# A change to a kernel

A Trainium2 kernel in Tile. Each change is traced through the code before it is run; then its result is given, and at the end why.

## The inputs

From the reference program:

~~~python
D_MODEL = 1024
BATCH = 1
SEQ = 512
DEPTH = 1
N_MEM = 256
GRID_W = 64
HY_W = 512
NA_HEADS = 8
NA_HEAD_DIM = 64
NA_W = NA_HEADS * NA_HEAD_DIM
NA_WIN_ROWS = 8
NA_WIN_COLS = 16
SC_W = 512
XA_HEADS = 4
XA_HEAD_DIM = D_MODEL // XA_HEADS
D_FF = 2816
HY_ORDER = 2
HY_EMB = 33
HY_HIDDEN = 64
HY_FAST_DECAY = 0.3
HY_SLOW_DECAY = 1.5
HY_TARGET = 1e-2
N_BRANCH = 3
EPS = 1e-6
PROJ_W = 3 * HY_W + 3 * NA_W + 3 * SC_W + N_BRANCH * D_MODEL
kernel_name = "hybrid_hyena_natten_shortconv_encoder"
_drawn_inputs = setup_inputs
def setup_inputs(seed: int = 0) -> dict:
    key = jax.random.key(seed)
    ks = jax.random.split(key, 24)
    def nrm(k, shape, scale):
        return jax.random.normal(k, shape, jnp.float32) * scale
    return {
        "x": nrm(ks[0], (BATCH, SEQ, D_MODEL), 1.0),
        "mem": nrm(ks[1], (BATCH, N_MEM, D_MODEL), 1.0),
        "norm_gains": 1.0 + nrm(ks[2], (DEPTH, 6, D_MODEL), 0.05),
        "mem_norm": 1.0 + nrm(ks[3], (DEPTH, D_MODEL), 0.05),
        "w_in": nrm(ks[4], (DEPTH, D_MODEL, PROJ_W), D_MODEL ** -0.5),
        "gate_bias": nrm(ks[5], (DEPTH, N_BRANCH, D_MODEL), 0.02),
        "hy_short_w": nrm(ks[6], (DEPTH, 3, 3 * HY_W), 3 ** -0.5),
        "hy_w1": nrm(ks[7], (DEPTH, HY_EMB, HY_HIDDEN), HY_EMB ** -0.5),
        "hy_b1": nrm(ks[8], (DEPTH, HY_HIDDEN), 0.02),
        "hy_w2": nrm(ks[9], (DEPTH, HY_HIDDEN, HY_HIDDEN), HY_HIDDEN ** -0.5),
        "hy_b2": nrm(ks[10], (DEPTH, HY_HIDDEN), 0.02),
        "hy_w3": nrm(ks[11], (DEPTH, HY_HIDDEN, 2 * HY_ORDER * HY_W), 0.05 * HY_HIDDEN ** -0.5),
        "hy_freq": 1.0 + nrm(ks[12], (DEPTH, 2, HY_HIDDEN), 0.05),
        "hy_bias": nrm(ks[13], (DEPTH, HY_ORDER, HY_W), 0.1),
        "na_rpb": nrm(ks[14], (DEPTH, NA_HEADS, 2 * NA_WIN_ROWS - 1, 2 * NA_WIN_COLS - 1), 0.02),
        "sc_conv_w": nrm(ks[15], (DEPTH, 3, SC_W), 3 ** -0.5),
        "w_branch": nrm(ks[16], (DEPTH, N_BRANCH, HY_W, D_MODEL), HY_W ** -0.5),
        "w_out": nrm(ks[17], (DEPTH, D_MODEL, D_MODEL), D_MODEL ** -0.5),
        "xa_wq": nrm(ks[18], (DEPTH, D_MODEL, D_MODEL), D_MODEL ** -0.5),
        "xa_wkv": nrm(ks[19], (DEPTH, D_MODEL, 2 * D_MODEL), D_MODEL ** -0.5),
        "xa_wo": nrm(ks[20], (DEPTH, D_MODEL, D_MODEL), D_MODEL ** -0.5),
        "ffn_up": nrm(ks[21], (DEPTH, D_MODEL, 2 * D_FF), D_MODEL ** -0.5),
        "ffn_conv": nrm(ks[22], (DEPTH, 3, 2 * D_FF), 3 ** -0.5),
        "ffn_down": nrm(ks[23], (DEPTH, D_FF, D_MODEL), D_FF ** -0.5),
    }
def setup_inputs(seed=0):
    import zlib
    import numpy as np
    out = dict(_drawn_inputs(seed))
    spreads = {}
    factors = {'gate_bias': 8.0, 'hy_b1': 8.0, 'hy_b2': 8.0, 'hy_freq': 8.0, 'na_rpb': 26.761}
    for name, (base, spread) in spreads.items():
        noise = np.random.default_rng([zlib.crc32(name.encode()), seed]).standard_normal(out[name].shape)
        drawn = base * np.exp(spread * noise) if base else spread * noise
        out[name] = __import__('jax').numpy.asarray(drawn.astype(out[name].dtype))
    for name, factor in factors.items():
        out[name] = (out[name] * factor).astype(out[name].dtype)
    return out
~~~

## The kernel

This version passes the check below. Parts that the changes do not touch are left out, as marked.

~~~python
from contextlib import ExitStack
import concourse.bass as bass
from concourse import mybir
F32 = mybir.dt.float32
F32R = mybir.dt.float32r
ACT = mybir.ActivationFunctionType
ALU = mybir.AluOpType
AX = mybir.AxisListType
PSUM = bass.MemoryType.PSUM
P = 128
L = 512
D = 1024
M = 256
KD = D // P
CH = 512
FF = 2816
KF = FF // P
EPS = 1e-6
PI = 3.1415925
G0, G2, G4, GM = 0, 8, 16, 24
GB = 32
HYW = GB + 24
SCW = HYW + 36
FFW = SCW + 12
NCOL = FFW + 132
def f(ap):
    return ap.bitcast(F32)
def rev(ap):
    pat = [list(q) for q in ap.ap]
    step, n = pat[-1]
    pat[-1] = [-step, n]
    return bass.AP(ap.tensor, ap.offset + (n - 1) * step, pat)
def shaped(ap, offset, *dims):
    return bass.AP(ap.tensor, ap.offset + offset, [list(ap.ap[0])] + [list(q) for q in dims])
class Trunk:
    def __init__(self, ctx, tc, d, dump=None):
        self.ctx, self.tc, self.nc, self.d = ctx, tc, tc.nc, d
        self.dump = dump or (lambda *a: None)
        self.blocks, self.share = 0, 0
        self.base = ctx.enter_context(tc.tile_pool(name="base", bufs=1))
        self.dram = ctx.enter_context(tc.tile_pool(name="scratch", bufs=1, space=bass.MemoryType.DRAM))
        self.psum = ctx.enter_context(tc.tile_pool(name="psum", bufs=1, space=PSUM))
    def pool(self, name, **kw):
        return self.tc.tile_pool(name=name, bufs=1, reuse_waits="tile", **kw)
    def mm_bank(self):
        return self.psum.tile([P, 512], F32, tag="mm", bufs=4, name="mm")
    def aux_bank(self):
        return self.psum.tile([P, 512], F32, tag="aux", bufs=4, name="aux")
    def tmp(self, tag, shape=(P, 512), bufs=2, dtype=F32):
        return self.base.tile(list(shape), dtype, tag=tag, bufs=bufs, name=tag)
    def high(self, out, in_, scale=1.0):
        self.nc.scalar.activation(out=out, in_=in_, func=ACT.Copy, bias=0.0, scale=scale)
    def low(self, out, in_, high, eng=None):
        (eng or self.nc.vector).tensor_tensor(out=out, in0=in_, in1=f(high), op=ALU.subtract)
    def split(self, out_h, out_l, in_):
        self.high(out_h, in_)
        self.low(out_l, in_, out_h)
    def mm3(self, out, a, b, first, last):
        (ah, al), (bh, bl) = a, b
        mm = self.nc.tensor.matmul
        mm(out, ah, bh, start=first, stop=False)
        mm(out, ah, bl, start=False, stop=False)
        mm(out, al, bh, start=False, stop=last)
    def block(self, src):
        b = self.base
        raw = b.tile([P, 1024], F32, tag="wr", bufs=3, name="wr")
        self.nc.sync.dma_start(out=raw[:], in_=src)
        h = b.tile([P, 1024], F32R, tag="wh", bufs=4, name="wh")
        lo = b.tile([P, 1024], F32R, tag="wl", bufs=4, name="wl")
        self.high(h[:], raw[:])
        self.low(lo[:], raw[:], h[:], self.nc.gpsimd if self.turn() else None)
        return h, lo
    def turn(self):
        self.blocks += 1
        return self.share and self.blocks % self.share == 0
    def colvec(self, c):
        return self.cols[:, c : c + 1]
    def constants(self):
        nc, b, d = self.nc, self.base, self.d
        self.cols = b.tile([P, NCOL], F32, name="cols")
        nc.sync.dma_start(out=self.cols[:], in_=d["cols"])
        self.ident = b.tile([P, P], F32, name="ident")
        nc.sync.dma_start(out=self.ident[:], in_=d["ident"])
        self.ones = b.tile([P, P], F32, name="ones")
        nc.vector.memset(self.ones[:], 1.0)
        self.half = b.tile([P, 4], F32, name="half")
        nc.vector.memset(self.half[:], -0.5)
    def rstd(self, ssq, n, eng=None):
        nc = self.nc
        r = self.tmp("rstd", (P, 4), bufs=4)
        (eng or nc.gpsimd).tensor_scalar(out=r[:, :n], in0=ssq, scalar1=1.0 / D, scalar2=EPS, op0=ALU.mult, op1=ALU.add)
        q = self.tmp("rstq", (P, 4), bufs=4)
        nc.gpsimd.tensor_tensor(out=q[:, :n], in0=r[:, :n], in1=self.half[:, :n], op=ALU.pow)
        return q
    def norm_columns(self, pool, src, n, gcol, name, keep):
        nc = self.nc
        nt = n // P
        raws, tot = [], None
        for k in range(KD):
            raw = pool.tile([P, n], F32, tag="nc_raw", bufs=KD, name="nc_raw")
            nc.sync.dma_start(out=raw[:], in_=src[:, k, :])
            sq = pool.tile([P, n], F32, tag="nc_sq", bufs=4, name="nc_sq")
            nc.scalar.activation(out=sq[:], in_=raw[:], func=ACT.Square)
            raws.append(raw)
            if k:
                nc.vector.tensor_tensor(out=sq[:], in0=sq[:], in1=tot[:], op=ALU.add)
            tot = sq
        ps = self.aux_bank()
        for j in range(nt):
            nc.tensor.matmul(ps[:, j : j + 1], tot[:, j * P : (j + 1) * P], self.ones[:, 0:1], start=j == 0, stop=j == nt - 1)
        r = self.rstd(ps[:, :nt], nt, nc.vector)
        bc = self.aux_bank()
        dg = pool.tile([P, nt, P], F32, name="diag")
        nc.vector.tensor_tensor(out=dg[:], in0=shaped(self.ident[:], 0, [0, nt], [1, P]), in1=shaped(r[:], 0, [1, nt], [0, P]),
                                op=ALU.mult)
        nc.tensor.matmul(bc[:, :n], self.ones[:], dg[:].rearrange("p a b -> p (a b)"), start=True, stop=True)
        hs, ls = [], []
        for k in range(KD):
            t = pool.tile([P, n], F32, tag="nc_sq", bufs=4, name="nc_t")
            nc.vector.scalar_tensor_tensor(
                out=t[:], in0=raws[k][:], scalar=self.colvec(gcol + k), in1=bc[:, :n], op0=ALU.mult, op1=ALU.mult
            )
            h = keep.tile([P, n], F32R, tag=name + "h", bufs=KD, name=name + "h")
            lo = keep.tile([P, n], F32R, tag=name + "l", bufs=KD, name=name + "l")
            self.split(h[:], lo[:], t[:])
            hs.append(h)
            ls.append(lo)
        return hs, ls
    def project(self, src, x, n=L):
        h, lo = self.block(src)
        ps = self.mm_bank()
        for k in range(KD):
            c = slice(k * P, (k + 1) * P)
            self.mm3(ps[:, :n], (h[:, c], lo[:, c]), (x[0][k][:], x[1][k][:]), k == 0, k == KD - 1)
        return ps
    def conv3(self, out, ps, col):
        nc = self.nc
        w0, w1, w2 = col
        nc.scalar.activation(out=out, in_=ps, func=ACT.Copy, bias=0.0, scale=self.colvec(w1))
        nc.vector.scalar_tensor_tensor(
            out=out[:, 1:L], in0=ps[:, 0 : L - 1], scalar=self.colvec(w0), in1=out[:, 1:L], op0=ALU.mult, op1=ALU.add
        )
        nc.vector.scalar_tensor_tensor(
            out=out[:, 0 : L - 1], in0=ps[:, 1:L], scalar=self.colvec(w2), in1=out[:, 0 : L - 1], op0=ALU.mult, op1=ALU.add
        )
    def sine(self, pool, ps, rows, bcol, fcol, name):
        nc, v = self.nc, self.nc.vector
        a, t, n = (pool.tile([rows, L], F32, tag="sin" + s, bufs=1, name=name) for s in "atn")
# ... lines 149 to 159 left out
    def filter_net(self, pool, keep):
        nc, d = self.nc, self.d
        sm = pool.tile([P, 4], F32, name="hysmall")
        nc.sync.dma_start(out=sm[:], in_=d["hy_small"])
        self.small = sm
        z = pool.tile([33, L], F32, name="z")
        nc.sync.dma_start(out=z[:], in_=d["z"])
        w1 = pool.tile([33, 64], F32, name="w1")
        nc.sync.dma_start(out=w1[:], in_=d["hy_w1"])
        w2 = pool.tile([64, P], F32, name="w2")
        nc.sync.dma_start(out=w2[:], in_=d["hy_w2"])
        ps = self.aux_bank()
        nc.tensor.matmul(ps[:64, :], w1[:], z[:], start=True, stop=True)
        h1 = self.sine(pool, ps[:64, :], 64, 0, 1, "sa")
        ps = self.aux_bank()
        nc.tensor.matmul(ps[:], w2[:], h1[:], start=True, stop=True)
        h2 = self.sine(pool, ps[:], P, 2, 3, "sb")
        hs = keep.tile([P, L], F32R, name="h2s")
# ... lines 178 to 180 left out
    def filters(self, pool, hs):
        nc, d = self.nc, self.d
        mats = {}
        for n in ("cos", "sin"):
            raw = pool.tile([P, 1024], F32, tag="fraw", bufs=1, name="fraw")
            nc.sync.dma_start(out=raw[:], in_=d["hy_" + n])
            h, lo = (pool.tile([P, 4, 256], F32R, name=n + s) for s in "hl")
            self.split(h[:], lo[:], raw[:].rearrange("p (a b) -> p a b", a=4))
            mats[n] = (h, lo)
        self.kd = self.dram.tile([2, 4, P, 2, 2, 256], F32, name="kd")
        for o in range(2):
            raw = pool.tile([P, 1024], F32, tag="fraw", bufs=1, name="fraw")
            nc.sync.dma_start(out=raw[:], in_=d["hy_w3"][o])
            bias = pool.tile([1, CH], F32, tag="od", bufs=2, name="hybias")
            nc.sync.dma_start(out=bias[:], in_=d["hy_bias"][:, o, :])
            w3a = pool.tile([P, 1024], F32R, name="w3a")
            w3b = pool.tile([P, 1024], F32R, name="w3b")
# ... lines 198 to 202 left out
            for t in range(4):
                dec = pool.tile([P, CH], F32, tag="dec", bufs=2, name="dec")
                nc.sync.dma_start(out=dec[:], in_=d["decay"][:, t, :])
                part = []
                for way in range(2):
# ... lines 208 to 212 left out
                    e = pool.tile([P, CH], F32, tag="hfb%d" % way, bufs=2, name="hfb")
# ... lines 214 to 217 left out
                for n, op in (("a", ALU.add), ("b", ALU.subtract)):
                    s = pool.tile([P, CH], F32, tag="ab" + n, bufs=1, name="ab" + n)
# ... lines 220 to 222 left out
                    h = pool.tile([P, CH], F32R, tag="h" + n, bufs=4, name="h" + n)
                    lo = pool.tile([P, CH], F32R, tag="l" + n, bufs=4, name="l" + n)
                    self.split(h[:], lo[:], s[:])
                    ab[n, t] = (h[:], lo[:])
            for ft in range(2):
                kt = [pool.tile([P, 2, 2, 256], F32, tag="kt", bufs=2, name="kt") for _ in range(2)]
                for ri, (n, m) in enumerate((("a", "cos"), ("b", "sin"))):
# ... lines 230 to 237 left out
                    od = pool.tile([P, CH], F32, tag="od", bufs=2, name="od")
# ... lines 239 to 250 left out
    def hyena_consts(self, pool):
        nc, d = self.nc, self.d
        self.phi = {}
        for n in ("fp", "fm", "ip", "im"):
            raw = self.base.tile([P, 1024], F32, tag="wr", bufs=3, name="wr")
            nc.sync.dma_start(out=raw[:], in_=d["hy_" + n])
            h, lo = (pool.tile([P, 1024], F32R, name=n + s) for s in "hl")
            self.split(h[:], lo[:], raw[:])
            self.phi[n] = (h, lo)
    def hyena_project(self, pool, c, x):
        got = []
        for part in range(3):
            for i in range(2):
                blk = part * 4 + 2 * c + i
                ps = self.project(self.d["w_in"][blk], x)
                t = pool.tile([P, L], F32, tag="vx%d" % part, bufs=4, name="vx%d" % part)
                self.conv3(t[:], ps[:], [HYW + tap * 12 + blk for tap in range(3)])
                got.append(t)
        return got[0:2], got[2:4], got[4:6]
    def long_conv(self, pool, c, o, v, gate):
        nc = self.nc
        sh = pool.tile([P, 4, 256], F32R, tag="sh", bufs=1, name="sh")
        sl = pool.tile([P, 4, 256], F32R, tag="sl", bufs=1, name="sl")
        for i in range(2):
            s = pool.tile([P, 2, 256], F32, tag="sfold", bufs=2, name="sfold")
# ... lines 276 to 285 left out
        for ft in range(4):
            k = pool.tile([P, 2, 256], F32, tag="kst", bufs=5, name="kst")
# ... lines 288 to 299 left out
            a, b = (pool.tile([P, 2, 256], F32, tag="cm" + s, bufs=2, name="cm" + s) for s in "ab")
            nc.vector.tensor_tensor(out=a[:], in0=pm3, in1=k[:], op=ALU.mult)
            nc.vector.tensor_tensor(out=b[:], in0=pm3, in1=shaped(k[:], 256, [-256, 2], [1, 256]), op=ALU.mult)
            y = pool.tile([P, 2, 256], F32, tag="cy", bufs=2, name="cy")
            nc.gpsimd.tensor_tensor(out=y[:, 0, :], in0=a[:, 0, :], in1=a[:, 1, :], op=ALU.subtract)
            nc.vector.tensor_tensor(out=y[:, 1, :], in0=b[:, 0, :], in1=b[:, 1, :], op=ALU.add)
            h = pool.tile([P, 2, 256], F32R, tag="yh", bufs=4, name="yh")
            lo = pool.tile([P, 2, 256], F32R, tag="yl", bufs=4, name="yl")
# ... lines 308 to 310 left out
        for i in range(2):
# ... lines 312 to 321 left out
            ws = pool.tile([P, 256], F32, tag="ws", bufs=2, name="ws")
            self.high(ws[:], uw[:, 256:512])
            y = pool.tile([P, 512], F32, tag="yc", bufs=2, name="yc")
# ... lines 325 to 327 left out
    def short_conv(self, pool, x):
        nc = self.nc
        out = []
        for i in range(4):
            pc = self.project(self.d["w_in"][28 + i], x)
            cg = pool.tile([P, L], F32, tag="scc", bufs=1, name="scc")
            self.high(cg[:], pc[:])
            px = self.project(self.d["w_in"][32 + i], x)
            cx = pool.tile([P, L], F32, tag="scx", bufs=1, name="scx")
            nc.vector.tensor_tensor(out=cx[:], in0=px[:], in1=cg[:], op=ALU.mult)
            t = pool.tile([P, L], F32, tag="sct", bufs=1, name="sct")
            self.conv3(t[:], cx[:], [SCW + tap * 4 + i for tap in range(3)])
            pb = self.project(self.d["w_in"][24 + i], x)
            y = pool.tile([P, L], F32, tag="yc", bufs=4, name="yc")
# ... lines 342 to 344 left out
    BASES = (0, 8, 24, 32)
    def values(self, pool, x):
        nc = self.nc
        banks = [self.mm_bank() for _ in range(4)]
        for kp in range(4):
# ... lines 350 to 356 left out
        vd = self.dram.tile([8, 64, CH], F32, name="vd")
        for j in range(4):
            t = pool.tile([P, CH], F32, tag="npt", bufs=2, name="vraw")
# ... lines 360 to 362 left out
        for b in range(4):
            for j in range(2):
                t = pool.tile([P, CH], F32, tag="v", bufs=8, name="v")
# ... lines 366 to 368 left out
    def natten(self, pool, yp, x):
        nc, d = self.nc, self.d
        mask = pool.tile([P, 3, 32], F32, name="mask")
# ... lines 372 to 374 left out
        for hp in range(4):
            pq = self.project(d["w_in"][12 + hp], x)
            qs = []
            for e in range(2):
                own, oth = slice(64 * e, 64 * e + 64), slice(64 - 64 * e, 128 - 64 * e)
                qa = pool.tile([P, L], F32R, tag="qa", bufs=4, name="qa")
# ... lines 381 to 387 left out
            for e in range(2):
                own, oth = slice(64 * e, 64 * e + 64), slice(64 - 64 * e, 128 - 64 * e)
                ka = pool.tile([P, L], F32R, tag="ka", bufs=4, name="ka")
                kb = pool.tile([P, L], F32R, tag="kb", bufs=4, name="kb")
# ... lines 392 to 399 left out
            for e in range(2):
                h = 2 * hp + e
                g = pool.tile([P, 8, 48], F32, tag="rpb", bufs=2, name="rpb")
# ... lines 403 to 405 left out
                for i, x0 in enumerate((16, 8, 0)):
                    t = pool.tile([P, 8, 32], F32, tag="gm%d" % i, bufs=2, name="gm")
# ... lines 408 to 411 left out
                for bp in range(2):
# ... lines 413 to 419 left out
                    s = pool.tile([P, 2, 256], F32, tag="nas", bufs=2, name="nas")
# ... lines 421 to 431 left out
                    pt = pool.tile([P, 512], F32, tag="npt", bufs=2, name="npt")
# ... lines 433 to 441 left out
            hi, lo = (yp.tile([P, L], F32R, tag="yb" + q, bufs=4, name="yb" + q) for q in "hl")
# ... lines 443 to 447 left out
        return out
    def softmax(self, pool, out, s, scale):
        nc = self.nc
        nm, sm, rs = (self.tmp("smx" + q, (P, 2), bufs=4) for q in "msr")
        nc.vector.tensor_reduce(out=nm[:], in_=s[:], axis=AX.X, op=ALU.max, negate=True)
        if scale != 1.0:
            nc.vector.tensor_scalar(out=nm[:], in0=nm[:], scalar1=scale, scalar2=None, op0=ALU.mult)
        for i in range(2):
            nc.scalar.activation(out=out[:, i, :], in_=s[:, i, :], func=ACT.Exp, bias=nm[:, i : i + 1], scale=scale,
                                 accum_out=sm[:, i : i + 1])
        nc.vector.reciprocal(out=rs[:], in_=sm[:])
        for i in range(2):
            nc.vector.tensor_scalar(out=out[:, i, :], in0=out[:, i, :], scalar1=rs[:, i : i + 1], scalar2=1.0,
                                    op0=ALU.mult, op1=ALU.mult)
    def split_tiles(self, pool, name, ys):
        out = []
        for y in ys:
            h, lo = (pool.tile([P, L], F32R, tag=name + q, bufs=4, name=name + q) for q in "hl")
            self.split(h[:], lo[:], y[:])
            out.append((h[:], lo[:]))
        return out
    def gate(self, pool, b, dt, x, tag, bufs):
        ps = self.project(self.d["w_in"][36 + 8 * b + dt], x)
        g = pool.tile([P, L], F32, tag=tag, bufs=bufs, name=tag)
        self.nc.scalar.activation(out=g[:], in_=ps[:], func=ACT.Sigmoid, bias=self.colvec(GB + 8 * b + dt), scale=1.0)
        return g
    def branch(self, w, i, y):
        ps = self.mm_bank()
        for k in range(4):
            c = slice(i * 512 + k * P, i * 512 + (k + 1) * P)
            self.mm3(ps[:], (w[0][:, c], w[1][:, c]), y[k], k == 0, k == 3)
        return ps
    def merge_first(self, pool, dp, x, ya, yc):
# ... lines 481 to 486 left out
        gc = [self.gate(pool, 2, 2 * dp + i, x, "gtmp", 2) for i in range(2)]
        w = self.block(self.d["w_branch"][dp, 2])
        for i in range(2):
            ps = self.branch(w, i, yc)
            nc.vector.tensor_tensor(out=gc[i][:], in0=ps[:], in1=gc[i][:], op=ALU.mult)
            nc.gpsimd.tensor_tensor(out=gs[i][:], in0=gs[i][:], in1=gc[i][:], op=ALU.add)
        gb = [self.gate(pool, 1, 2 * dp + i, x, "gmid", 4) for i in range(2)]
        return gs, gb
    def merge_last(self, mp, dp, first, yb):
        nc = self.nc
        gs, gb = first
        out = []
        w = self.block(self.d["w_branch"][dp, 1])
        for i in range(2):
            ps = self.branch(w, i, yb)
            nc.vector.tensor_tensor(out=gb[i][:], in0=ps[:], in1=gb[i][:], op=ALU.mult)
            nc.vector.tensor_tensor(out=gs[i][:], in0=gs[i][:], in1=gb[i][:], op=ALU.add)
            h, lo = (mp.tile([P, L], F32R, tag="m" + q, bufs=KD, name="m" + q) for q in "hl")
            self.split(h[:], lo[:], gs[i][:])
            out.append((h, lo))
        return out
    def token_product(self, wres, src, lhs, after):
        w = {}
        for kp in range(4):
            w[0, kp] = self.block(src[0, kp])
        for kp in range(4):
            raw = self.base.tile([P, 1024], F32, tag="wr", bufs=3, name="wr")
            self.nc.sync.dma_start(out=raw[:], in_=src[1, kp])
            h, lo = (wres.tile([P, 1024], F32R, tag="wres" + q, bufs=4, name="wres") for q in "hl")
            self.split(h[:], lo[:], raw[:])
            w[1, kp] = (h, lo)
        for j in range(4):
            js = slice(j * P, (j + 1) * P)
            banks = []
            for n in range(2):
                ps = self.mm_bank()
                for k in range(KD):
                    c = slice((k % 2) * 512, (k % 2 + 1) * 512)
                    self.mm3(ps[:], tuple(q[:, js] for q in lhs[k]), tuple(q[:, c] for q in w[n, k // 2]), k == 0, k == KD - 1)
                banks.append(ps)
            after(j, banks)
    def gain(self, i):
        g = self.res.tile([P, D], F32, tag="gb", bufs=2, name="gb")
        self.nc.sync.dma_start(out=g[:], in_=self.d["gains"][i].partition_broadcast(P))
        return g
    def square_sum(self, acc, in_, junk):
        self.nc.scalar.activation(out=junk, in_=in_, func=ACT.Square, accum_out=acc)
    def post_norm(self, j, banks, gain):
        nc = self.nc
        acc = self.tmp("ssqp", (P, 2), bufs=4)
        t = self.res.tile([P, D], F32, tag="nt", bufs=2, name="nt")
        for n in range(2):
            self.square_sum(acc[:, n : n + 1], banks[n][:], t[:, n * 512 : (n + 1) * 512])
        tot = self.tmp("ssqt", (P, 1), bufs=4)
        nc.gpsimd.tensor_tensor(out=tot[:], in0=acc[:, 0:1], in1=acc[:, 1:2], op=ALU.add)
        r = self.rstd(tot[:], 1)
        for n in range(2):
            c = slice(n * 512, (n + 1) * 512)
            nc.vector.scalar_tensor_tensor(out=t[:, c], in0=banks[n][:], scalar=r[:, 0:1], in1=gain[:, c],
                                           op0=ALU.mult, op1=ALU.mult)
        nc.vector.tensor_tensor(out=self.xr[j][:], in0=self.xr[j][:], in1=t[:], op=ALU.add)
    def pre_norm(self, j, gain, ht):
        nc = self.nc
        x = self.xr[j]
        acc = self.tmp("ssqx", (P, 1), bufs=4)
        t = self.res.tile([P, D], F32, tag="nt", bufs=2, name="nt")
        self.square_sum(acc[:], x[:], t[:])
        r = self.rstd(acc[:], 1)
        nc.vector.scalar_tensor_tensor(out=t[:], in0=x[:], scalar=r[:, 0:1], in1=gain[:], op0=ALU.mult, op1=ALU.mult)
        js = slice((j % 2) * P, (j % 2 + 1) * P)
        h, lo = ht[j // 2]
        for q in range(2):
            tr = self.aux_bank()
            for k in range(4):
                c = q * 512 + k * P
                nc.tensor.transpose(tr[:, k * P : (k + 1) * P], t[:, c : c + P], self.ident[:])
            t3 = tr[:].rearrange("p (a b) -> p a b", a=4)
            self.split(h[:, 4 * q : 4 * q + 4, js], lo[:, 4 * q : 4 * q + 4, js], t3)
    def halves(self, pool, name):
        return [tuple(pool.tile([P, KD, 256], F32R, name=name + q + str(i)) for q in "hl") for i in range(2)]
    def project_half(self, ps, w, ht, i):
        for k in range(KD):
            c = slice(k * P, (k + 1) * P)
            self.mm3(ps[:, i * 256 : (i + 1) * 256], tuple(q[:, c] for q in w), tuple(q[:, k, :] for q in ht[i]),
                     i == 0 and k == 0, i == 1 and k == KD - 1)
    def memory(self, kv, mem):
        nc, d = self.nc, self.d
        km = []
        for kt in range(KD):
            ps = self.project(d["xa_wk"][kt], mem, M)
            h, lo = (kv.tile([P, M], F32R, tag="km" + q, bufs=KD, name="km") for q in "hl")
            self.split(h[:], lo[:], ps[:, :M])
            km.append((h[:], lo[:]))
        vm = [tuple(kv.tile([P, D], F32R, name="vm%d%s" % (j, q)) for q in "hl") for j in range(2)]
        for n in range(2):
            banks = [self.mm_bank() for _ in range(2)]
            for kp in range(4):
                h, lo = self.block(d["xa_wv"][n, kp])
                for kk in range(2):
                    k = 2 * kp + kk
                    c = slice(kk * 512, (kk + 1) * 512)
                    for j in range(2):
                        js = slice(j * P, (j + 1) * P)
                        self.mm3(banks[j][:], (mem[0][k][:, js], mem[1][k][:, js]), (h[:, c], lo[:, c]), k == 0, k == KD - 1)
            for j in range(2):
                c = slice(n * 512, (n + 1) * 512)
                self.split(vm[j][0][:, c], vm[j][1][:, c], banks[j][:])
        return km, vm
    def queries(self, pool, ht):
        q = []
        for kt in range(KD):
            w = self.block(self.d["xa_wq"][kt])
            ps = self.mm_bank()
            for i in range(2):
                self.project_half(ps, w, ht, i)
            h, lo = (pool.tile([P, L], F32R, tag="xq" + s, bufs=KD, name="xq") for s in "hl")
            self.split(h[:], lo[:], ps[:])
            q.append((h, lo))
        return q
    def attend(self, pool, op, q, km, vm):
        nc = self.nc
        out = []
        for h in range(4):
            pts = [self.aux_bank() for _ in range(2)]
            for tp in range(2):
                ps = self.aux_bank()
                for i in range(2):
                    js = slice((2 * tp + i) * P, (2 * tp + i + 1) * P)
                    for kk in range(2):
                        kt = 2 * h + kk
                        self.mm3(ps[:, i * 256 : (i + 1) * 256], tuple(s[:, js] for s in q[kt]), km[kt],
                                 i == 0 and kk == 0, i == 1 and kk == 1)
                s = pool.tile([P, 2, 256], F32, tag="xas", bufs=2, name="xas")
                self.softmax(pool, s, ps[:].rearrange("p (a b) -> p a b", a=2), 0.0625)
                for i in range(2):
                    js = slice((2 * tp + i) * P, (2 * tp + i + 1) * P)
                    for j in range(2):
                        nc.tensor.matmul(pts[j][:, js], s[:, i, j * P : (j + 1) * P], self.ident[:], is_transpose=True,
                                         start=tp == 0 and i == 0, stop=tp == 1 and i == 1)
            pt = []
            for j in range(2):
                hi, lo = (op.tile([P, L], F32R, tag="pt" + s, bufs=4, name="pt") for s in "hl")
                self.split(hi[:], lo[:], pts[j][:])
                pt.append((hi[:], lo[:]))
            for v in range(2):
                c = slice(h * 256 + v * P, h * 256 + (v + 1) * P)
                ps = self.mm_bank()
                for j in range(2):
                    self.mm3(ps[:], tuple(s[:, c] for s in vm[j]), pt[j], j == 0, j == 1)
                hi, lo = (op.tile([P, L], F32R, tag="o" + s, bufs=KD, name="o") for s in "hl")
                self.split(hi[:], lo[:], ps[:])
                out.append((hi, lo))
        return out
    AHEAD = 4
    def mlp_up(self, tp, ap, ht):
        nc, d = self.nc, self.d
        order = [i + KF * s for i in range(KF) for s in range(2)]
        pend = []
        for c in order[: self.AHEAD]:
            w = self.block(d["ffn_up"][c])
            ps = self.mm_bank()
            self.project_half(ps, w, ht, 0)
            pend.append((w, ps))
        act = []
        for n, c in enumerate(order):
            if n < self.AHEAD:
                w, ps = pend[n]
            else:
                w = self.block(d["ffn_up"][c])
                ps = self.mm_bank()
                self.project_half(ps, w, ht, 0)
            self.project_half(ps, w, ht, 1)
            val = n % 2
            u = tp.tile([P, L], F32, tag="u%d" % val, bufs=2, name="u")
            self.conv3(u[:], ps[:], [FFW + tap * 44 + c for tap in range(3)])
            if not val:
                nc.scalar.activation(out=u[:], in_=u[:], func=ACT.Gelu_apprx_tanh)
                g = u
            else:
                nc.vector.tensor_tensor(out=u[:], in0=u[:], in1=g[:], op=ALU.mult)
                h, lo = (ap.tile([P, L], F32R, tag="act" + q, bufs=KF, name="act") for q in "hl")
                self.split(h[:], lo[:], u[:])
                act.append((h, lo))
        return act
    LATE = 6
    def mlp_down(self, yp, act):
        nc, d = self.nc, self.d
        gain = self.gain(5)
        acc = [self.tmp("ssqp", (P, 2), bufs=4) for _ in range(4)]
        ys = [yp.tile([P, 512], F32, tag="y0", bufs=4, name="y0") for _ in range(4)]
        for n in range(2):
            banks = [self.mm_bank() for _ in range(4)]
            ws = []
            def one(j, k):
                c = slice((k % 2) * 512, (k % 2 + 1) * 512)
                js = slice(j * P, (j + 1) * P)
                self.mm3(banks[j][:], tuple(q[:, js] for q in act[k]), tuple(q[:, c] for q in ws[k // 2]), k == 0, k == KF - 1)
            late = self.LATE if n else 0
            for kp in range(KF // 2):
                ws.append(self.block(d["ffn_down"][n, kp]))
                for k in (2 * kp, 2 * kp + 1):
                    if k < KF - late:
                        for j in range(4):
                            one(j, k)
            for j in range(4):
                for k in range(KF - late, KF):
                    one(j, k)
                t = yp.tile([P, 512], F32, tag="y1", bufs=3, name="y1")
                self.square_sum(acc[j][:, n : n + 1], banks[j][:], t[:])
                if not n:
                    nc.vector.tensor_tensor(out=ys[j][:], in0=banks[j][:], in1=gain[:, 0:512], op=ALU.mult)
                    continue
                tot = self.tmp("ssqt", (P, 1), bufs=4)
                nc.gpsimd.tensor_tensor(out=tot[:], in0=acc[j][:, 0:1], in1=acc[j][:, 1:2], op=ALU.add)
                r = self.rstd(tot[:], 1)
                x = self.xr[j]
                rows = slice(j * P, (j + 1) * P)
                nc.vector.scalar_tensor_tensor(out=x[:, 0:512], in0=ys[j][:], scalar=r[:, 0:1], in1=x[:, 0:512],
                                               op0=ALU.mult, op1=ALU.add)
                nc.sync.dma_start(out=d["out"][rows, 0:512], in_=x[:, 0:512])
                nc.vector.scalar_tensor_tensor(out=t[:], in0=banks[j][:], scalar=r[:, 0:1], in1=gain[:, 512:D],
                                               op0=ALU.mult, op1=ALU.mult)
                nc.vector.tensor_tensor(out=x[:, 512:D], in0=x[:, 512:D], in1=t[:], op=ALU.add)
                nc.sync.dma_start(out=d["out"][rows, 512:D], in_=x[:, 512:D])
    def go(self):
        tc, nc, d = self.tc, self.nc, self.d
        right, left = ExitStack(), ExitStack()
        def on_right(name):
            return right.enter_context(self.pool(name, side="right"))
        def on_left(name):
            return left.enter_context(self.pool(name))
        hp = on_right("ht")
        sc = on_left("short")
        hy = on_left("hyena")
        with self.pool("net") as pm:
            hs = self.filter_net(pm, hp)
            self.constants()
# ... lines 724 to 739 left out
        yc = self.split_tiles(yp, "yc", yc)
        left.close()
        gp = on_right("gates")
        with self.pool("natten") as na:
            yb = self.natten(na, yp, x)
        mp = on_left("merged")
        first, merged = [], []
        for step in range(6):
            if step >= 2:
                merged += self.merge_last(mp, step - 2, first[step - 2], yb)
            if step < 4:
                first.append(self.merge_first(gp, step, x, ya, yc))
        right.close()
        self.res = on_right("residual")
        self.xr = []
        for j in range(4):
            t = self.res.tile([P, D], F32, tag="xr", bufs=4, name="xr")
            nc.sync.dma_start(out=t[:], in_=d["x"][j * P : (j + 1) * P, :])
            self.xr.append(t)
        inner = ExitStack()
        h2 = self.halves(inner.enter_context(self.pool("h2", side="right")), "h2")
        mpool = inner.enter_context(self.pool("memn", side="right"))
        g1, g2 = self.gain(1), self.gain(2)
        def after_merge(j, banks):
            self.post_norm(j, banks, g1)
            self.pre_norm(j, g2, h2)
        with self.pool("memnorm") as mn:
            mem = self.norm_columns(mn, d["memt"], M, GM, "mn", mpool)
        with self.pool("wres") as wres:
            self.token_product(wres, d["w_out"], merged, after_merge)
        left.close()
        for j in range(4):
            self.dump("x1%d" % j, self.xr[j])
        kv = on_left("kv")
        km, vm = self.memory(kv, mem)
        qp = on_left("queries")
        q = self.queries(qp, h2)
        inner.close()
        op = inner.enter_context(self.pool("attended", side="right"))
        o = self.attend(qp, op, q, km, vm)
        left.close()
        h3 = self.halves(on_left("h3"), "h3")
        g3, g4 = self.gain(3), self.gain(4)
        def after_attention(j, banks):
            self.post_norm(j, banks, g3)
            self.pre_norm(j, g4, h3)
        with self.pool("wres2") as wres:
            self.token_product(wres, d["xa_wo"], o, after_attention)
        inner.close()
        for j in range(4):
            self.dump("x2%d" % j, self.xr[j])
        ap = on_right("act")
        with self.pool("up", side="right") as tp:
            act = self.mlp_up(tp, ap, h3)
        left.close()
        with self.pool("down") as yp:
            self.mlp_down(yp, act)
        right.close()
def host(a):
    import math
    import numpy as np
    f32 = np.float32
    c = np.ascontiguousarray
    def fcols(w):
        k, n = w.shape
        return c(w.reshape(k // P, P, n // P, P).transpose(2, 1, 0, 3).reshape(n // P, P, k))
    def trows(w):
        k, n = w.shape
        return c(w.reshape(k // 256, 2, P, n // 512, 512).transpose(3, 0, 2, 1, 4).reshape(n // 512, k // 256, P, 1024))
    def vec(v):
        return v.reshape(-1, P).T
# ... lines 811 to 815 left out
    ins["w_branch"] = c(br.reshape(4, 3, P, 1024))
    ins["w_out"] = trows(a["w_out"][0])
    ins["xa_wq"] = fcols(a["xa_wq"][0])
    ins["xa_wk"] = fcols(a["xa_wkv"][0][:, :D])
# ... lines 820 to 849 left out
    kk = np.arange(0, 512, 2)
# ... lines 851 to 863 left out
    at = np.arange(32)[None, :]
    mask = []
    for b, base in ((0, 0), (1, 8), (3, 32)):
        first = np.clip(16 * b + back - 8, 0, 48) - base
        mask.append(np.where((at >= first) & (at < first + 16), 0.0, -1e30).astype(f32))
    ins["na_mask"] = c(np.tile(np.stack(mask, axis=1), (8, 1, 1)))
    ins["ident"] = np.eye(P, dtype=f32)
    return ins
def kernel(**inputs):
# ... lines 873 to 878 left out
    d = {n: nc.dram_tensor("in_" + n, v.shape, F32, kind="ExternalInput").ap() for n, v in arrays.items()}
    d["out"] = nc.dram_tensor("out", (L, D), F32, kind="ExternalOutput").ap()
# ... lines 881 to 885 left out
~~~

## The check

Each version is built for the chip and then run in the instruction-level simulator with its race detector on. The run must end, and the outputs must be finite and agree with the reference within bounds. A version can fail by a data race, a semaphore race, a deadlock, NaN or inf, wrong values, a read of memory that it has not written, or a refusal by the build. The simulator fills memory that was never written with NaN and refuses most reads of bytes that still belong to an earlier tile. Tile gives a tile its slot at its first write; tiles of one tag take their slots in the order in which the code first writes them, while other ready work may be reordered; a deadlock over slots is found when the kernel is built. The race detector takes semaphore waits and drains, with what follows from them, as order. Queue order serves between TensorE's matmuls and transposes, except in the row-tile case below; on another engine it does not order a compute instruction's write after an earlier compute instruction's read, whatever the distance. It also counts as data races, when nothing orders them, two engines on one PSUM bank and 32-partition quadrant, reads included; two matmuls from different row tiles of one tiling mode into one bank and quadrant; and two Pool instructions in which different Q7 cores both read or both write the same 16 partitions, the cores being counted from each operand's start partition. A wait on an engine's compute instruction covers its earlier compute instructions. Most reads of SBUF or PSUM bytes last written under another tensor's name are refused, padding included.

## Change 1, to the kernel above

~~~diff
--- before.py
+++ after.py
@@ -85,6 +85,8 @@
         nc.vector.memset(self.ones[:], 1.0)
         self.half = b.tile([P, 4], F32, name="half")
         nc.vector.memset(self.half[:], -0.5)
+        self.eps = b.tile([P, 1], F32, name="eps")
+        nc.vector.memset(self.eps[:], EPS)
     def rstd(self, ssq, n, eng=None):
         nc = self.nc
         r = self.tmp("rstd", (P, 4), bufs=4)
@@ -505,8 +507,9 @@
             self.split(h[:], lo[:], gs[i][:])
             out.append((h, lo))
         return out
-    def token_product(self, wres, src, lhs, after):
+    def token_product(self, wres, src, lhs, gain, gain2, ht):
         w = {}
+        late = None
         for kp in range(4):
             w[0, kp] = self.block(src[0, kp])
         for kp in range(4):
@@ -524,121 +527,132 @@
                     c = slice((k % 2) * 512, (k % 2 + 1) * 512)
                     self.mm3(ps[:], tuple(q[:, js] for q in lhs[k]), tuple(q[:, c] for q in w[n, k // 2]), k == 0, k == KD - 1)
                 banks.append(ps)
-            after(j, banks)
+            if late is not None:
+                self.turn_tile(j - 1, late, ht)
+            self.post_norm(j, banks, gain)
+            late = self.pre_norm(j, gain2)
+        return lambda: self.turn_tile(3, late, ht)
     def gain(self, i):
         g = self.res.tile([P, D], F32, tag="gb", bufs=2, name="gb")
         self.nc.sync.dma_start(out=g[:], in_=self.d["gains"][i].partition_broadcast(P))
         return g
     def square_sum(self, acc, in_, junk):
         self.nc.scalar.activation(out=junk, in_=in_, func=ACT.Square, accum_out=acc)
+    def rstd_sqrt(self, ssq, rest=None):
+        nc = self.nc
+        bias = self.eps[:, 0:1]
+        if rest is not None:
+            e = self.tmp("rste", (P, 1), bufs=4)
+            nc.vector.tensor_scalar(out=e[:], in0=rest, scalar1=1.0 / D, scalar2=EPS, op0=ALU.mult, op1=ALU.add)
+            bias = e[:]
+        q = self.tmp("rstr", (P, 1), bufs=4)
+        nc.scalar.activation(out=q[:], in_=ssq, func=ACT.Sqrt, bias=bias, scale=1.0 / D)
+        r = self.tmp("rstq", (P, 4), bufs=4)
+        nc.vector.reciprocal(out=r[:, 0:1], in_=q[:])
+        return r
     def post_norm(self, j, banks, gain):
         nc = self.nc
         acc = self.tmp("ssqp", (P, 2), bufs=4)
         t = self.res.tile([P, D], F32, tag="nt", bufs=2, name="nt")
         for n in range(2):
             self.square_sum(acc[:, n : n + 1], banks[n][:], t[:, n * 512 : (n + 1) * 512])
-        tot = self.tmp("ssqt", (P, 1), bufs=4)
-        nc.gpsimd.tensor_tensor(out=tot[:], in0=acc[:, 0:1], in1=acc[:, 1:2], op=ALU.add)
-        r = self.rstd(tot[:], 1)
+        r = self.rstd_sqrt(acc[:, 1:2], acc[:, 0:1])
         for n in range(2):
             c = slice(n * 512, (n + 1) * 512)
             nc.vector.scalar_tensor_tensor(out=t[:, c], in0=banks[n][:], scalar=r[:, 0:1], in1=gain[:, c],
                                            op0=ALU.mult, op1=ALU.mult)
         nc.vector.tensor_tensor(out=self.xr[j][:], in0=self.xr[j][:], in1=t[:], op=ALU.add)
-    def pre_norm(self, j, gain, ht):
-        nc = self.nc
+    def pre_norm(self, j, gain):
         x = self.xr[j]
         acc = self.tmp("ssqx", (P, 1), bufs=4)
         t = self.res.tile([P, D], F32, tag="nt", bufs=2, name="nt")
         self.square_sum(acc[:], x[:], t[:])
-        r = self.rstd(acc[:], 1)
-        nc.vector.scalar_tensor_tensor(out=t[:], in0=x[:], scalar=r[:, 0:1], in1=gain[:], op0=ALU.mult, op1=ALU.mult)
+        r = self.rstd_sqrt(acc[:])
+        self.nc.vector.scalar_tensor_tensor(out=t[:], in0=x[:], scalar=r[:, 0:1], in1=gain[:], op0=ALU.mult, op1=ALU.mult)
+        return t
+    def turn_tile(self, j, t, ht):
         js = slice((j % 2) * P, (j % 2 + 1) * P)
         h, lo = ht[j // 2]
         for q in range(2):
             tr = self.aux_bank()
             for k in range(4):
                 c = q * 512 + k * P
-                nc.tensor.transpose(tr[:, k * P : (k + 1) * P], t[:, c : c + P], self.ident[:])
+                self.nc.tensor.transpose(tr[:, k * P : (k + 1) * P], t[:, c : c + P], self.ident[:])
             t3 = tr[:].rearrange("p (a b) -> p a b", a=4)
             self.split(h[:, 4 * q : 4 * q + 4, js], lo[:, 4 * q : 4 * q + 4, js], t3)
     def halves(self, pool, name):
-        return [tuple(pool.tile([P, KD, 256], F32R, name=name + q + str(i)) for q in "hl") for i in range(2)]
+        return [tuple(pool.tile([P, KD, 256], F32R, tag=name + q, bufs=2, name=name + q) for q in "hl") for i in range(2)]
     def project_half(self, ps, w, ht, i):
         for k in range(KD):
             c = slice(k * P, (k + 1) * P)
             self.mm3(ps[:, i * 256 : (i + 1) * 256], tuple(q[:, c] for q in w), tuple(q[:, k, :] for q in ht[i]),
                      i == 0 and k == 0, i == 1 and k == KD - 1)
-    def memory(self, kv, mem):
-        nc, d = self.nc, self.d
+    def keys(self, kv, mem, tiles):
         km = []
-        for kt in range(KD):
-            ps = self.project(d["xa_wk"][kt], mem, M)
+        for kt in tiles:
+            ps = self.project(self.d["xa_wk"][kt], mem, M)
             h, lo = (kv.tile([P, M], F32R, tag="km" + q, bufs=KD, name="km") for q in "hl")
             self.split(h[:], lo[:], ps[:, :M])
             km.append((h[:], lo[:]))
-        vm = [tuple(kv.tile([P, D], F32R, name="vm%d%s" % (j, q)) for q in "hl") for j in range(2)]
-        for n in range(2):
-            banks = [self.mm_bank() for _ in range(2)]
-            for kp in range(4):
-                h, lo = self.block(d["xa_wv"][n, kp])
+        return km
+    def memory_values(self, vm, mem, n):
+        banks = [self.mm_bank() for _ in range(2)]
+        for kp in range(4):
+            h, lo = self.block(self.d["xa_wv"][n, kp])
+            for kk in range(2):
+                k = 2 * kp + kk
+                c = slice(kk * 512, (kk + 1) * 512)
+                for j in range(2):
+                    js = slice(j * P, (j + 1) * P)
+                    self.mm3(banks[j][:], (mem[0][k][:, js], mem[1][k][:, js]), (h[:, c], lo[:, c]), k == 0, k == KD - 1)
+        c = slice(n * 512, (n + 1) * 512)
+        for j in range(2):
+            self.split(vm[j][0][:, c], vm[j][1][:, c], banks[j][:])
+    def query(self, pool, ht, kt):
+        w = self.block(self.d["xa_wq"][kt])
+        ps = self.mm_bank()
+        for i in range(2):
+            self.project_half(ps, w, ht, i)
+        h, lo = (pool.tile([P, L], F32R, tag="qo" + s, bufs=10, name="xq") for s in "hl")
+        self.split(h[:], lo[:], ps[:])
+        return h, lo
+    def scores(self, pool, h, q, km):
+        out = []
+        for tp in range(2):
+            ps = self.aux_bank()
+            for i in range(2):
+                js = slice((2 * tp + i) * P, (2 * tp + i + 1) * P)
                 for kk in range(2):
-                    k = 2 * kp + kk
-                    c = slice(kk * 512, (kk + 1) * 512)
-                    for j in range(2):
-                        js = slice(j * P, (j + 1) * P)
-                        self.mm3(banks[j][:], (mem[0][k][:, js], mem[1][k][:, js]), (h[:, c], lo[:, c]), k == 0, k == KD - 1)
+                    kt = 2 * h + kk
+                    self.mm3(ps[:, i * 256 : (i + 1) * 256], tuple(s[:, js] for s in q[kt]), km[kt],
+                             i == 0 and kk == 0, i == 1 and kk == 1)
+            s = pool.tile([P, 2, 256], F32, tag="xas", bufs=4, name="xas")
+            self.softmax(pool, s, ps[:].rearrange("p (a b) -> p a b", a=2), 0.0625)
+            out.append(s)
+        return out
+    def turn_scores(self, pool, ss):
+        pt = []
+        for j in range(2):
+            tr = self.aux_bank()
+            for i in range(4):
+                self.nc.tensor.transpose(tr[:, i * P : (i + 1) * P], ss[i // 2][:, i % 2, j * P : (j + 1) * P], self.ident[:])
+            hi, lo = (pool.tile([P, L], F32R, tag="pt" + s, bufs=2, name="pt") for s in "hl")
+            self.split(hi[:], lo[:], tr[:])
+            pt.append((hi[:], lo[:]))
+        return pt
+    def attended(self, pool, h, pt, vm):
+        out = []
+        for v in range(2):
+            c = slice(h * 256 + v * P, h * 256 + (v + 1) * P)
+            ps = self.mm_bank()
             for j in range(2):
-                c = slice(n * 512, (n + 1) * 512)
-                self.split(vm[j][0][:, c], vm[j][1][:, c], banks[j][:])
-        return km, vm
-    def queries(self, pool, ht):
-        q = []
-        for kt in range(KD):
-            w = self.block(self.d["xa_wq"][kt])
-            ps = self.mm_bank()
-            for i in range(2):
-                self.project_half(ps, w, ht, i)
-            h, lo = (pool.tile([P, L], F32R, tag="xq" + s, bufs=KD, name="xq") for s in "hl")
-            self.split(h[:], lo[:], ps[:])
-            q.append((h, lo))
-        return q
-    def attend(self, pool, op, q, km, vm):
-        nc = self.nc
-        out = []
-        for h in range(4):
-            pts = [self.aux_bank() for _ in range(2)]
-            for tp in range(2):
-                ps = self.aux_bank()
-                for i in range(2):
-                    js = slice((2 * tp + i) * P, (2 * tp + i + 1) * P)
-                    for kk in range(2):
-                        kt = 2 * h + kk
-                        self.mm3(ps[:, i * 256 : (i + 1) * 256], tuple(s[:, js] for s in q[kt]), km[kt],
-                                 i == 0 and kk == 0, i == 1 and kk == 1)
-                s = pool.tile([P, 2, 256], F32, tag="xas", bufs=2, name="xas")
-                self.softmax(pool, s, ps[:].rearrange("p (a b) -> p a b", a=2), 0.0625)
-                for i in range(2):
-                    js = slice((2 * tp + i) * P, (2 * tp + i + 1) * P)
-                    for j in range(2):
-                        nc.tensor.matmul(pts[j][:, js], s[:, i, j * P : (j + 1) * P], self.ident[:], is_transpose=True,
-                                         start=tp == 0 and i == 0, stop=tp == 1 and i == 1)
-            pt = []
-            for j in range(2):
-                hi, lo = (op.tile([P, L], F32R, tag="pt" + s, bufs=4, name="pt") for s in "hl")
-                self.split(hi[:], lo[:], pts[j][:])
-                pt.append((hi[:], lo[:]))
-            for v in range(2):
-                c = slice(h * 256 + v * P, h * 256 + (v + 1) * P)
-                ps = self.mm_bank()
-                for j in range(2):
-                    self.mm3(ps[:], tuple(s[:, c] for s in vm[j]), pt[j], j == 0, j == 1)
-                hi, lo = (op.tile([P, L], F32R, tag="o" + s, bufs=KD, name="o") for s in "hl")
-                self.split(hi[:], lo[:], ps[:])
-                out.append((hi, lo))
+                self.mm3(ps[:], tuple(s[:, c] for s in vm[j]), pt[j], j == 0, j == 1)
+            hi, lo = (pool.tile([P, L], F32R, tag="qo" + s, bufs=10, name="o") for s in "hl")
+            self.split(hi[:], lo[:], ps[:])
+            out.append((hi, lo))
         return out
     AHEAD = 4
-    def mlp_up(self, tp, ap, ht):
+    def mlp_up(self, tp, ap, ht, last):
         nc, d = self.nc, self.d
         order = [i + KF * s for i in range(KF) for s in range(2)]
         pend = []
@@ -647,6 +661,7 @@
             ps = self.mm_bank()
             self.project_half(ps, w, ht, 0)
             pend.append((w, ps))
+        last()
         act = []
         for n, c in enumerate(order):
             if n < self.AHEAD:
@@ -696,9 +711,7 @@
                 if not n:
                     nc.vector.tensor_tensor(out=ys[j][:], in0=banks[j][:], in1=gain[:, 0:512], op=ALU.mult)
                     continue
-                tot = self.tmp("ssqt", (P, 1), bufs=4)
-                nc.gpsimd.tensor_tensor(out=tot[:], in0=acc[j][:, 0:1], in1=acc[j][:, 1:2], op=ALU.add)
-                r = self.rstd(tot[:], 1)
+                r = self.rstd_sqrt(acc[j][:, 1:2], acc[j][:, 0:1])
                 x = self.xr[j]
                 rows = slice(j * P, (j + 1) * P)
                 nc.vector.scalar_tensor_tensor(out=x[:, 0:512], in0=ys[j][:], scalar=r[:, 0:1], in1=x[:, 0:512],
@@ -756,44 +769,53 @@
             t = self.res.tile([P, D], F32, tag="xr", bufs=4, name="xr")
             nc.sync.dma_start(out=t[:], in_=d["x"][j * P : (j + 1) * P, :])
             self.xr.append(t)
-        inner = ExitStack()
-        h2 = self.halves(inner.enter_context(self.pool("h2", side="right")), "h2")
+        inner, h_pool = ExitStack(), ExitStack()
+        hpool = h_pool.enter_context(self.pool("h", side="right"))
+        h2 = self.halves(hpool, "h")
         mpool = inner.enter_context(self.pool("memn", side="right"))
         g1, g2 = self.gain(1), self.gain(2)
-        def after_merge(j, banks):
-            self.post_norm(j, banks, g1)
-            self.pre_norm(j, g2, h2)
+        with self.pool("wres") as wres:
+            last = self.token_product(wres, d["w_out"], merged, g1, g2, h2)
+        left.close()
         with self.pool("memnorm") as mn:
             mem = self.norm_columns(mn, d["memt"], M, GM, "mn", mpool)
-        with self.pool("wres") as wres:
-            self.token_product(wres, d["w_out"], merged, after_merge)
-        left.close()
+        kv_pool = ExitStack()
+        kv = kv_pool.enter_context(self.pool("kv"))
+        km = self.keys(kv, mem, range(4))
+        last()
+        km += self.keys(kv, mem, range(4, 8))
+        vm = [tuple(kv.tile([P, D], F32R, name="vm%d%s" % (j, q)) for q in "hl") for j in range(2)]
+        for n in range(2):
+            self.memory_values(vm, mem, n)
         for j in range(4):
             self.dump("x1%d" % j, self.xr[j])
-        kv = on_left("kv")
-        km, vm = self.memory(kv, mem)
-        qp = on_left("queries")
-        q = self.queries(qp, h2)
         inner.close()
-        op = inner.enter_context(self.pool("attended", side="right"))
-        o = self.attend(qp, op, q, km, vm)
-        left.close()
-        h3 = self.halves(on_left("h3"), "h3")
+        qp = inner.enter_context(self.pool("queries", side="right"))
+        q, ss, pt, o = [], {}, {}, []
+        for h in range(6):
+            if h < 4:
+                q += [self.query(qp, h2, 2 * h + i) for i in range(2)]
+            if 2 <= h:
+                o += self.attended(qp, h - 2, pt[h - 2], vm)
+            if 1 <= h < 5:
+                pt[h - 1] = self.turn_scores(qp, ss[h - 1])
+            if h < 4:
+                ss[h] = self.scores(qp, h, q, km)
+        kv_pool.close()
+        h3 = self.halves(hpool, "h")
         g3, g4 = self.gain(3), self.gain(4)
-        def after_attention(j, banks):
-            self.post_norm(j, banks, g3)
-            self.pre_norm(j, g4, h3)
         with self.pool("wres2") as wres:
-            self.token_product(wres, d["xa_wo"], o, after_attention)
+            last = self.token_product(wres, d["xa_wo"], o, g3, g4, h3)
         inner.close()
         for j in range(4):
             self.dump("x2%d" % j, self.xr[j])
-        ap = on_right("act")
-        with self.pool("up", side="right") as tp:
-            act = self.mlp_up(tp, ap, h3)
-        left.close()
+        ap = on_left("act")
+        with self.pool("up") as tp:
+            act = self.mlp_up(tp, ap, h3, last)
+        h_pool.close()
         with self.pool("down") as yp:
             self.mlp_down(yp, act)
+        left.close()
         right.close()
 def host(a):
     import math
~~~

### Trace

1. Hunks in order.
   - constants: new base tile `eps` [P,1], memset to EPS.
   - token_product: takes gains and `ht`, delays the transposes of tile j by one trip, and returns a lambda for j=3.
   - `rstd_sqrt`: new tags `rste` and `rstr`, sharing `rstq`. post_norm, pre_norm and mlp_down use it; `ssqt` goes.
   - pre_norm returns `t` (tag `nt`, 2 slots); `turn_tile` does the transposes.
   - halves: tags `hh`/`hl`, bufs=2.
   - memory becomes `keys` and `memory_values`. queries/attend become `query`, `scores`, `turn_scores` and `attended`, with tags `qo` 10, `xas` 4, `pt` 2.
   - mlp_up calls `last()` after the four early blocks.
   - go: pools reordered; `h` is kept on the right through mlp_up, and `act`/`up` move to the left.

2. `eps` and the root. `nc.vector.memset(self.eps[:], EPS)` writes the whole tile inside `constants()`, which go calls long before post_norm. With `rest`, the bias is acc0/D+EPS and the activation gives sqrt(acc1/D + bias). Without it, sqrt(ssq/D + EPS). `reciprocal` then gives the reciprocal root, equal to the old pow -0.5. The Trainium skill (ScalarE: Activation LUTs) allows a [128,1] bias pointer with an immediate scale, and recommends a Sqrt activation with VectorE's reciprocal over Rsqrt. Its measured sqrt error is tens of ULP in [1,2), far below any visible difference here. Bias, input and output are all fp32 in SBUF at partition 0. Only column 0 of the `rstq` tile is written, and all new users read `r[:, 0:1]`, so no unwritten column is met.

3. `nt` slots. Trip 0: post_norm takes slot A, pre_norm takes B and returns it. Trip 1: matmuls, then `turn_tile(0, late)` reads B; post_norm reuses A after the add that read it; pre_norm's first write takes B after those transposes. Trip 2 repeats this. Trip 3: `turn_tile(2)`, post_norm A, pre_norm B; B stays live in the lambda. Can any `nt` write come before `last()`? Between the first product and `last()` only norm_columns and keys run, neither using `nt`. After the second product nothing writes `nt`. The slot cycle closes.

4. Column coverage of `ht`. turn_tile j writes columns (j%2)*128.. of half j//2, all eight k through q=0,1. h2: j=0,1,2 inside the product, j=3 in `last()` between the two `keys` calls, and the first `query` follows. h3: mlp_up's first four `project_half(ps, w, ht, 0)` read half 0, complete from j=0,1. `last()` fills the rest of half 1 before any `project_half(..., 1)`. Each read is preceded by a write.

5. `hh`/`hl` slots across the two calls. h3[0] is first written by the second product's turn_tile(0), needing h2[0] free; its last reader is query kt=7 at h=3, earlier in the code. h3[1] waits for h2[1] the same way. Both have two slots, and four tiles per tag are written in list order. There is no cycle.

6. PSUM. At mlp_up's `last()` four mm banks are held with open groups, while turn_tile uses `aux`, a different tag with four slots. Each aux bank is released by its split. Half 0 then half 1 in one mm bank keeps one start at i==0,k==0; the intervening transposes touch other banks, so their bit clearing cannot reach the open groups.

7. Attention pipeline, all h. Could it be that `qo` runs out?
   - h=0: q0,q1 (2 used), scores 0 read them.
   - h=1: q2,q3 (4), transposes of ss0, scores 1.
   - h=2: q4,q5, o0,o1 (8), transposes of ss1, scores 2.
   - h=3: q6,q7 (10), then o2,o3 take slots of q0,q1, whose readers were issued at h=0.
   - h=4: o4,o5 take those of q2,q3. h=5: o6,o7 take those of q4,q5.

   Eight o tiles are live at the end, within ten. `pt`: attended(h-2) reads its two before turn_scores(h-1) writes the next two. `xas`: at most four live. `scores(h)` needs q[2h+1], already appended, and km of eight entries. The supply is enough.

8. Values in attention. `ss[i // 2][:, i % 2, j*P...]` goes to column block i, which is token tile 2*tp+i as before. The transposes now each use the default flags; the Trainium skill (PSUM) says first_mm clears bits, not data, and nothing accumulates, so four blocks per bank survive. The o list is ordered 2h+v, matching token_product's k. `vm` is filled for n=0,1 before the loop.

9. Pool nesting. Right: residual, h, memn; memn closes, queries opens, and closes after wres2 has read `o`; h closes after mlp_up; residual last. Left: merged, wres inside; then memnorm, kv, wres2 each alone; then act with up and down nested. `mem` in memn is read by keys and memory_values before `inner.close()`. Each closing pool is on top of its side. The lambdas read only residual, h, base and PSUM, all still open.

10. Space, mlp_up peak per partition.
    - base: wr/wh/wl 45056, cols 960 (944 padded), ident and ones 1024, half and eps 64.
    - small tags rstd, rstq, smx×3, ssqp, ssqx, rste, rstr: nine × 4 × 32 = 1152. Base is 48256.
    - residual 8192+8192+16384 = 32768; h 4×8192 = 32768; act 22×2×2048 = 90112; up 8192.

    The sum is 212096 against 208 KiB = 212992, leaving 896. The old sum was 160 lower with the same large parts. The wres2 peak: 48256+32768+32768+57344+32768 = 203904, and the kv phase is the same. The first wres: 48256+32768+32768+16384+32768+32768 = 195712. All fit, with the mlp_up margin thin if left-out lines hold other base tiles.

11. Other buffers. `gb`: g3,g4 follow the last uses of g1,g2; gain(5) follows g3's. `wh`: product blocks are released at j=3 before keys needs them. norm_columns moved later but uses no weight slot; its `aux` banks are free by then. Removed Pool adds took no shared result with them: `ssqt` has no remaining printed reader.

12. Weighing. No fault followed from any step. The riskiest access is h3 half 1 in mlp_up, closed by `last()` standing before the loop with `project_half(ps, w, ht, 1)`. The remaining doubt is the thin margin and the left-out lines. The forecast is a pass.

Verdict before the run: it passes the check (chance of passing: 88 in 100).

### Result

The version passed the check.

## Why change 1 passed

A near version deadlocked:

~~~text
DeadlockException: Deadlock detected!
Tile gb_9477 (needed by I-9478, InstDMACopy from kernel.py::537) is waiting for a slot of tag 'gb' (without tag= or offset=, a tile's tag is its name) of pool 'residual' (bufs=2); all of that tag's slots are held by gb_6341, gb_6343.
Tile xas_5888 (needed by I-5894, InstActivation from kernel.py::458) is waiting for a slot of tag 'xas' (without tag= or offset=, a tile's tag is its name) of pool 'queries' (bufs=4); all of that tag's slots are held by xas_5556, xas_5580, xas_5722, xas_5746.
[cut]
~~~

From that version to this one (the hunks that bear on the fault; 6 others are left out):

~~~diff
--- before.py
+++ after.py
@@ -779,25 +780,28 @@
         with self.pool("memnorm") as mn:
             mem = self.norm_columns(mn, d["memt"], M, GM, "mn", mpool)
-        kv = on_left("kv")
+        kv_pool = ExitStack()
+        kv = kv_pool.enter_context(self.pool("kv"))
         km = self.keys(kv, mem, range(4))
         last()
         km += self.keys(kv, mem, range(4, 8))
         vm = [tuple(kv.tile([P, D], F32R, name="vm%d%s" % (j, q)) for q in "hl") for j in range(2)]
-        self.memory_values(vm, mem, 0)
+        for n in range(2):
+            self.memory_values(vm, mem, n)
         for j in range(4):
             self.dump("x1%d" % j, self.xr[j])
-        qp = on_left("queries")
-        q, ss, pt, o = [], [], [], []
-        for h in range(4):
-            q += [self.query(qp, h2, 2 * h + i) for i in range(2)]
-            ss.append(self.scores(qp, h, q, km))
-        self.memory_values(vm, mem, 1)
         inner.close()
-        op = inner.enter_context(self.pool("attended", side="right"))
-        for h in range(4):
-            pt = self.turn_scores(op, ss[h])
-            o += self.attended(op, h, pt, vm)
-        left.close()
-        h3 = self.halves(on_left("h3"), "h3")
+        qp = inner.enter_context(self.pool("queries", side="right"))
+        q, ss, pt, o = [], {}, {}, []
+        for h in range(6):
+            if h < 4:
+                q += [self.query(qp, h2, 2 * h + i) for i in range(2)]
+            if 2 <= h:
+                o += self.attended(qp, h - 2, pt[h - 2], vm)
+            if 1 <= h < 5:
+                pt[h - 1] = self.turn_scores(qp, ss[h - 1])
+            if h < 4:
+                ss[h] = self.scores(qp, h, q, km)
+        kv_pool.close()
+        h3 = self.halves(hpool, "h")
         g3, g4 = self.gain(3), self.gain(4)
         with self.pool("wres2") as wres:
~~~

The place most easily broken was the supply of `xas` slots, four under `tag="xas", bufs=4`. Each call of `scores` first-writes two score tiles, and a slot frees only after `turn_scores` has read its tile. In this version `pt[h - 1] = self.turn_scores(qp, ss[h - 1])` stands before `ss[h] = self.scores(qp, h, q, km)`. The fifth tile, at h=2, takes a slot of `ss[0]`, whose transposes were written at h=1.

The near version called `ss.append(self.scores(qp, h, q, km))` for all four heads, eight tiles, before the loop with `turn_scores`. Its message shows that: xas_5888 waits while xas_5556, xas_5580, xas_5722 and xas_5746, four tiles, hold all slots. By code order they are heads 0 and 1, and their readers are written after the blocked write.

The `gb` line is likely a consequence. By the ids, gb_6341 and gb_6343 come after xas_5888, so they are likely g3 and g4, and gb_9477 is `gain(5)`. The second product, their reader, needs `o`, which never comes.

The rule, from the check's statement and the message, is that tiles of one tag are first written in code order, and a slot whose reader can run only after the waiting write cannot be freed. The build found this, so no near-version program reached a chip.

The trace in hindsight. Step 7 decided it: it ran all six trips and found `qo`, `pt` and `xas` sufficient. Its `xas` part was only "at most four live"; recounted, at most two are still unread in code order when a `scores` call has finished, so the claim holds. The ten `qo` slots and two `pt` pairs also recount correctly. Step 10 recounts to 212096 bytes, leaving about 700 of about 212,800. The pass settles the doubt about that margin and the left-out base tiles for this build. It also settles that the build accepts the pool nesting of step 9 and the slot order of steps 3 and 5. The chip itself: not run.

To carry over. When a loop is split so that producers of a tag's tiles run ahead of their readers, count the tiles first-written before the first reader against that tag's `bufs`.
